# A change to a kernel

A Trainium2 kernel in Tile. Each change is traced through the code before it is run; then its result is given, and at the end why.

## The inputs

From the reference program:

~~~python
D_MODEL = 2048
BATCH = 1
SEQ = 256
DEPTH = 4
N_MIXERS = 3
EPS = 1e-6
BLOCK = 128
NEG_INF = -1e30
N_BUCKETS = 32
MAX_DISTANCE = 128
N_BIAS_HEADS = 32
MEM_LEN = 256
MEM_HEADS = 4
MEM_HEAD_DIM = 256
MEM_WIDTH = MEM_HEADS * MEM_HEAD_DIM
SELF_WIDTH = D_MODEL
BRANCH_WIDTH = SELF_WIDTH + MEM_WIDTH
A_HEADS = 16
A_Q_LORA = 1536
A_KV_LORA = 512
A_NOPE = 128
A_ROPE = 64
A_V = 128
ROPE_THETA = 10000.0
A_IN = A_Q_LORA + A_KV_LORA + A_ROPE + MEM_WIDTH + BRANCH_WIDTH
B_HEADS = N_BIAS_HEADS
B_KV_HEADS = 4
B_HEAD_DIM = 64
IDX_HEADS = 16
IDX_DIM = 64
IDX_TOPK_MAX = 256
B_IN = (B_HEADS * B_HEAD_DIM + 2 * B_KV_HEADS * B_HEAD_DIM + IDX_HEADS * IDX_DIM
        + IDX_DIM + IDX_HEADS + MEM_WIDTH + BRANCH_WIDTH)
C_HEADS = N_BIAS_HEADS
C_KV_HEADS = 4
C_HEAD_DIM = 64
WINDOW = 128
C_IN = C_HEADS * C_HEAD_DIM + 2 * C_KV_HEADS * C_HEAD_DIM + MEM_WIDTH + BRANCH_WIDTH
N_A = (DEPTH + 2) // 3
N_B = (DEPTH + 1) // 3
N_C = DEPTH // 3
_drawn_inputs = setup_inputs
def setup_inputs(seed: int = 0) -> dict:
    key = jax.random.key(seed)
    ks = jax.random.split(key, 16)
    nrm = jax.random.normal
    f32 = jnp.float32
    return {
        "x": nrm(ks[0], (BATCH, SEQ, D_MODEL), f32),
        "mem": nrm(ks[1], (BATCH, MEM_LEN, D_MODEL), f32),
        "norm_in": 1.0 + 0.02 * nrm(ks[2], (DEPTH, D_MODEL), f32),
        "final_norm": 1.0 + 0.02 * nrm(ks[3], (D_MODEL,), f32),
        "mem_norm": 1.0 + 0.02 * nrm(ks[4], (D_MODEL,), f32),
        "rel_bias": 0.2 * nrm(ks[5], (N_BUCKETS, N_BIAS_HEADS), f32),
        "w_in_a": nrm(ks[6], (N_A, D_MODEL, A_IN), f32) * D_MODEL ** -0.5,
        "a_q_norm": 1.0 + 0.02 * nrm(ks[7], (N_A, A_Q_LORA), f32),
        "w_uq": nrm(ks[8], (N_A, A_Q_LORA, A_HEADS * (A_NOPE + A_ROPE)), f32) * A_Q_LORA ** -0.5,
        "a_kv_norm": 1.0 + 0.02 * nrm(ks[9], (N_A, A_KV_LORA), f32),
        "w_ukv": nrm(ks[10], (N_A, A_KV_LORA, A_HEADS * (A_NOPE + A_V)), f32) * A_KV_LORA ** -0.5,
        "w_in_b": nrm(ks[11], (N_B, D_MODEL, B_IN), f32) * D_MODEL ** -0.5,
        "w_in_c": nrm(ks[12], (N_C, D_MODEL, C_IN), f32) * D_MODEL ** -0.5,
        "c_sinks": nrm(ks[13], (N_C, C_HEADS), f32),
        "w_mem_kv": nrm(ks[14], (DEPTH, D_MODEL, 2 * MEM_WIDTH), f32) * D_MODEL ** -0.5,
        "w_out": nrm(ks[15], (DEPTH, BRANCH_WIDTH, D_MODEL), f32) * BRANCH_WIDTH ** -0.5,
    }
def setup_inputs(seed=0):
    import zlib
    import numpy as np
    out = dict(_drawn_inputs(seed))
    spreads = {}
    factors = {'norm_in': 3.601,
     'final_norm': 2.943,
     'mem_norm': 8.0,
     'a_q_norm': 8.0,
     'a_kv_norm': 8.0,
     'c_sinks': 5.247}
    for name, (base, spread) in spreads.items():
        noise = np.random.default_rng([zlib.crc32(name.encode()), seed]).standard_normal(out[name].shape)
        drawn = base * np.exp(spread * noise) if base else spread * noise
        out[name] = __import__('jax').numpy.asarray(drawn.astype(out[name].dtype))
    for name, factor in factors.items():
        out[name] = (out[name] * factor).astype(out[name].dtype)
    return out
~~~

## The kernel

This version passes the check below.

~~~python
import math
from contextlib import ExitStack
import concourse.bass as bass
import concourse.tile as tile
from concourse import mybir
from concourse._compat import with_exitstack
F32 = mybir.dt.float32
F32R = mybir.dt.float32r
I32 = mybir.dt.int32
AF = mybir.ActivationFunctionType
OP = mybir.AluOpType
AX = mybir.AxisListType
P = 128
S = 256
D = 2048
EPS = 1e-6
NEG = -1e30
TAKEN = -3e38
BIG = 3e38
A_QL, A_KVL, A_ROPE, A_NOPE = 1536, 512, 64, 128
MEMW = 1024
ST = 2
N_TAB = 384
PQ, AUX, WR = 5, 3, 5
@with_exitstack
def kernel_body(ctx: ExitStack, tc: tile.TileContext, a: dict, out: bass.AP,
                             kinds=(0, 1, 2, 0)):
    nc = tc.nc
    depth = len(kinds)
    cst = ctx.enter_context(tc.tile_pool(name="cst", bufs=1))
    wp = ctx.enter_context(tc.tile_pool(name="wp", bufs=1))
    act = ctx.enter_context(tc.tile_pool(name="act", bufs=1))
    wk = ctx.enter_context(tc.tile_pool(name="wk", bufs=1))
    ps = ctx.enter_context(tc.tile_pool(name="ps", bufs=1, space=bass.MemoryType.PSUM))
    dr = ctx.enter_context(tc.tile_pool(name="dr", bufs=1, space=bass.MemoryType.DRAM))
    def misc(name, dt=F32):
        return ps.tile([P, 512], dt, name=name, tag="mp", bufs=4)
    def tmp(name, n=512, dt=F32):
        return wk.tile([P, n], dt, name=name, tag=f"t{n}", bufs=3)
    def small(name, n, dt=F32, bufs=None):
        return wk.tile([P, n], dt, name=name, tag=f"s{n}" if bufs is None else name,
                       bufs=bufs or 6)
    def f32(ap):
        return ap.bitcast(F32)
    def part_tile(dt=F32R):
        return wk.tile([P, 512], dt, name="hl", tag="hl", bufs=3)
    def copy_act(o, i, scale=1.0):
        nc.scalar.activation(o, i, AF.Copy, scale=scale)
    def split(hi, lo, src):
        copy_act(hi, src)
        nc.vector.tensor_sub(lo, src, f32(hi))
    x = [cst.tile([P, D], F32, name=f"x{t}") for t in range(2)]
    xin = a["x"].rearrange("b (t p) d -> t p (b d)", p=P)
    min_ = a["mem"].rearrange("b (t p) d -> t p (b d)", p=P)
    ident = cst.tile([P, P], F32, name="ident")
    nc.scalar.dma_start(ident, a["c_ident"])
    rows = cst.tile([P, P], F32, name="rows")
    mrow = []
    def vectors(src, o, n, eng):
        if len(src.shape) == 2:
            src = src.rearrange("l d -> (l d)")
        eng.dma_start(rows[o:o + n, :], src.rearrange("(r c) -> r c", c=P))
    def memory_rows(c):
        q = act.tile([P, 2, 512], F32, name="mrow", tag="pq", bufs=PQ)
        mrow.append(q)
        for t in range(2):
            eng = nc.scalar if t else nc.sync
            eng.dma_start(q[:, t, :], min_[t][:, c * 512:(c + 1) * 512])
    gvec = cst.tile([P, P], F32, name="gvec")
    def vectors_T(o, n):
        gp = misc("gp")
        nc.tensor.transpose(gp[:, :n], rows[o:o + n, :], ident[o:o + n, o:o + n])
        nc.vector.tensor_copy(gvec[:, o:o + n], gp[:, :n])
    memory_rows(0)
    vectors(a["mem_norm"], 0, 16, nc.gpsimd)
    memory_rows(1)
    vectors_T(0, 16)
    warm = small("warm", 2)
    nc.vector.memset(warm, 0.0)
    nc.scalar.activation(warm, warm, AF.Exp)
    identr = cst.tile([P, P], F32R, name="identr")
    nc.vector.tensor_copy(identr, ident)
    ones = cst.tile([P, P], F32, name="ones")
    nc.vector.memset(ones, 1.0)
    caus = cst.tile([P, S], F32, name="caus")
    cos = cst.tile([P, 2, A_ROPE], F32, name="cos")
    sin = cst.tile([P, 2, A_ROPE], F32, name="sin")
    nsink = cst.tile([P, 32], F32, name="nsink")
    def late_constants():
        for c in range(2):
            for t in range(2):
                cs = slice(c * 1024, (c + 1) * 1024)
                nc.sync.dma_start(x[t][:, cs], xin[t][:, cs])
        vectors(a["norm_in"], 64, 64, nc.sync)
        vectors(a["a_q_norm"], 32, 24, nc.sync)
        vectors(a["a_kv_norm"], 56, 8, nc.sync)
        vectors_T(64, 64)
        vectors_T(32, 32)
        tc.keep_in_program_order(nc.gpsimd.dma_start(caus, a["c_caus"]))
        tc.keep_in_program_order(nc.gpsimd.dma_start(cos, a["c_cos"].rearrange("(t p) d -> p t d", p=P)))
        tc.keep_in_program_order(nc.gpsimd.dma_start(sin, a["c_sin"].rearrange("(t p) d -> p t d", p=P)))
        sk = a["c_sinks"]
        tc.keep_in_program_order(nc.gpsimd.dma_start(
            nsink, bass.AP(tensor=sk.tensor, offset=sk.offset, ap=[[0, P], [1, 32]])))
        nc.vector.tensor_scalar(nsink, nsink, -1.0, None, op0=OP.mult)
    flat = [dr.tile([32, N_TAB], F32, name=f"flat{v}") for v in range(2)]
    tabs = [[dr.tile([P, 8, N_TAB], F32, name=f"tab{v}{g}") for g in range(4)] for v in range(2)]
    def bias_table(v):
        oh = wk.tile([32, N_TAB], F32, name="oh", tag="t512", bufs=3)
        nc.gpsimd.dma_start(oh, a["c_onehot"])
        rb = wk.tile([32, 32], F32, name="rb", tag="rb", bufs=1)
        nc.gpsimd.dma_start(rb, a["rel_bias"])
        mk = wk.tile([32, N_TAB], F32, name=f"mk{v}", tag="t512", bufs=3)
        nc.gpsimd.dma_start(mk, a["c_tabmask"][v])
        pt = misc("pt")
        nc.tensor.matmul(pt[:32, :N_TAB], rb, oh, start=True, stop=True)
        tb = act.tile([P, 2, 4, S], F32, name=f"tb{v}", tag="y", bufs=2)[:32, 0, :2, :].rearrange(
            "p a b -> p (a b)")[:, :N_TAB]
        nc.vector.tensor_add(tb, pt[:32, :N_TAB], mk)
        nc.gpsimd.dma_start(flat[v], tb)
    def table_copies(v, g):
        src = bass.AP(tensor=flat[v].tensor, offset=flat[v].offset + g * 8 * N_TAB,
                      ap=[[0, P], [1, 8 * N_TAB]])
        tc.keep_in_program_order(nc.gpsimd.dma_start(tabs[v][g].rearrange("p h n -> p (h n)"), src))
    def rsqrt_mean(dst, ssq, n):
        m = ssq.shape[-1]
        v = small("rv", m)
        nc.vector.tensor_scalar(v, ssq, 1.0 / n, EPS, op0=OP.mult, op1=OP.add)
        i0 = small("ri", m, I32)
        nc.vector.tensor_scalar(i0, v.bitcast(I32), 1, None, op0=OP.arith_shift_right)
        i1 = small("rj", m, I32)
        nc.vector.tensor_scalar(i1, i0, -1.0, float(0x5F3759DF), op0=OP.mult, op1=OP.add)
        y = i1.bitcast(F32)
        for it in range(3):
            u = small("ru", m)
            nc.vector.scalar_tensor_tensor(u, y, -0.5, y, op0=OP.mult, op1=OP.mult)
            w = small("rw", m)
            nc.vector.tensor_mul(w, u, v)
            y2 = dst if it == 2 else small("ry", m)
            nc.vector.scalar_tensor_tensor(y2, w, 1.5, y, op0=OP.add, op1=OP.mult)
            y = y2
    def spread(dst, cols):
        pr = misc("spr")
        for t in range(2):
            dg = wk.tile([P, S], F32, name="dg", tag="z", bufs=3)[:, :P]
            nc.vector.tensor_scalar(dg, ident, cols[:, t:t + 1], None, op0=OP.mult)
            nc.tensor.matmul(pr[:, t * P:(t + 1) * P], ones, dg, start=True, stop=True)
        nc.vector.tensor_copy(dst, pr[:, :S])
    def to_features(dst, t, src, gcol, n=4):
        tp = misc("tp")
        for j in range(n):
            nc.tensor.transpose(tp[:, j * P:(j + 1) * P], src[:, j * P:(j + 1) * P], ident)
        xg = tmp("xg")
        nc.vector.tensor_mul(xg[:, :n * P].rearrange("p (j c) -> p j c", j=n),
                             tp[:, :n * P].rearrange("p (j c) -> p j c", j=n),
                             gvec[:, gcol:gcol + n][:, :, None].to_broadcast([P, n, P]))
        sl = slice(t * P, (t + 1) * P)
        g3 = xg[:, :n * P].rearrange("p (j c) -> p j c", j=n)
        split(dst[:, 0, :n, sl], dst[:, 1, :n, sl], g3)
    def square_sum(col, src):
        junk = tmp("junk")
        nc.scalar.activation(junk[:, :src.shape[-1]], src, AF.Square, accum_out=col)
    def stage(w, k0, m, cols):
        n = cols[1] if len(cols) == 2 else cols[1] * cols[4]
        wr = wp.tile([P, ST * 512], F32, name="wr", tag="wr", bufs=WR)
        src = w[k0 * P:(k0 + m) * P, :].rearrange("(k p) n -> p k n", p=P)
        dst = wr[:, :m * n].rearrange("p (k n) -> p k n", k=m)
        if len(cols) == 2:
            nc.sync.dma_start(dst, src[:, :, cols[0]:cols[0] + n])
        else:
            c0, r, step, off, width = cols
            for k in range(m):
                nc.sync.dma_start(dst[:, k, :].rearrange("p (r c) -> p r c", r=r),
                                  src[:, k, c0:c0 + r * step].rearrange("p (r c) -> p r c", r=r)
                                  [:, :, off:off + width])
        return wr, n
    def parts_of(wr, c0, n):
        wh = wp.tile([P, 512], F32R, name="wh", tag="wh", bufs=3)
        wl = wp.tile([P, 512], F32R, name="wl", tag="wl", bufs=3)
        split(wh[:, :n], wl[:, :n], wr[:, c0:c0 + n])
        return wh, wl
    def rows_by(xt, kts, w, k0, cols, name):
        acc = [ps.tile([P, 512], F32, name=f"acc_{name}{t}", tag="acc", bufs=4) for t in range(2)]
        for s in range(0, kts, ST):
            m = min(ST, kts - s)
            wr, n = stage(w, k0 + s, m, cols)
            for k in range(m):
                wh, wl = parts_of(wr, k * n, n)
                q = xt[(s + k) // 4]
                for t in range(2):
                    xh, xl = (q[:, v, (s + k) % 4, t * P:(t + 1) * P] for v in range(2))
                    first, last = s + k == 0, s + k == kts - 1
                    nc.tensor.matmul(acc[t][:, :n], xh, wh[:, :n], start=first, stop=False)
                    nc.tensor.matmul(acc[t][:, :n], xh, wl[:, :n], start=False, stop=False)
                    nc.tensor.matmul(acc[t][:, :n], xl, wh[:, :n], start=False, stop=last)
        return acc
    def columns_by(xt, kts, w, k0, cols, name):
        acc = [ps.tile([P, 2, S], F32, name=f"acc_{name}{j}", tag="acc", bufs=4) for j in range(2)]
        for s in range(0, kts, 2 * ST):
            m = min(2 * ST, kts - s)
            wr, n = stage(w, k0 + s, m, cols)
            for k2 in range(0, m, 2):
                wh, wl = parts_of(wr, k2 * S, 2 * S)
                for k in range(2):
                    kt = s + k2 + k
                    q = xt[kt // 4]
                    for j in range(2):
                        o = k * S + j * P
                        nc.tensor.matmul(acc[j], wh[:, o:o + P], q[:, :, kt % 4, :],
                                         start=kt == 0, stop=False)
                    for j in range(2):
                        o = k * S + j * P
                        nc.tensor.matmul(acc[j][:, 0, :], wl[:, o:o + P], q[:, 0, kt % 4, :],
                                         start=False, stop=kt == kts - 1)
        return acc
    def total(acc, name="z"):
        z = wk.tile([P, S], F32, name=name, tag="z", bufs=3)
        copy_act(z, acc[:, 1, :])
        nc.vector.tensor_add(z, z, acc[:, 0, :])
        return z
    def head_parts(dst, acc):
        for j in range(2):
            copy_act(dst[:, 0, j, :], acc[j][:, 0, :])
            z = wk.tile([P, S], F32, name="zl", tag="z", bufs=3)
            nc.vector.tensor_sub(z, acc[j][:, 0, :], f32(dst)[:, 0, j, :])
            nc.vector.tensor_add(dst[:, 1, j, :], z, acc[j][:, 1, :])
    class Norm:
        def __init__(self, layer):
            self.layer = layer
            self.ss = small("xss", 8, bufs=2)
            self.at = []
        def chunk(self, c):
            q = act.tile([P, 2, 4, S], F32R, name="xT", tag="xT", bufs=4)
            self.at.append(q)
            for t in range(2):
                src = x[t][:, c * 512:(c + 1) * 512]
                to_features(q, t, src, 64 + self.layer * 16 + c * 4)
                square_sum(self.ss[:, t * 4 + c:t * 4 + c + 1], src)
        def finish(self):
            s2 = small("xs2", 2)
            nc.vector.tensor_reduce(s2, self.ss.rearrange("p (t c) -> p t c", t=2), AX.X, OP.add)
            self.rstd = small("xr", 2, bufs=3)
            rsqrt_mean(self.rstd, s2, D)
            self.eighth = small("x8", 2, bufs=3)
            nc.vector.tensor_scalar(self.eighth, self.rstd, 0.125, None, op0=OP.mult)
            half = small("xh", 2)
            nc.vector.tensor_scalar(half, self.rstd, 0.5, None, op0=OP.mult)
            self.half = wk.tile([P, S], F32, name="half", tag="half", bufs=1)
            spread(self.half, half)
        def col(self, which, t):
            return getattr(self, which)[:, t:t + 1]
    mkT = [[dr.tile([P, 2, 2, S], F32R, name=f"mkT{i}{h}") for h in range(4)] for i in range(depth)]
    mv = [[dr.tile([P, 2, 2, 512], F32R, name=f"mv{i}{p}") for p in range(2)] for i in range(depth)]
    def memory():
        mrstd = cst.tile([P, 2], F32, name="mrstd")
        m16 = cst.tile([P, 2], F32, name="m16")
        mbc = act.tile([P, S], F32, name="mbc", tag="kr", bufs=1)
        mss = small("mss", 8, bufs=2)
        mT = []
        for c in range(4):
            if c < 2:
                memory_rows(c + 2)
            q = act.tile([P, 2, 4, S], F32R, name="mT", tag=f"big{c}")
            mT.append(q)
            for t in range(2):
                to_features(q, t, mrow[c][:, t, :], c * 4)
                square_sum(mss[:, t * 4 + c:t * 4 + c + 1], mrow[c][:, t, :])
        s2 = small("ms2", 2)
        nc.vector.tensor_reduce(s2, mss.rearrange("p (t c) -> p t c", t=2), AX.X, OP.add)
        rsqrt_mean(mrstd, s2, D)
        nc.vector.tensor_scalar(m16, mrstd, 0.0625, None, op0=OP.mult)
        spread(mbc, m16)
        copies = [(v, g) for v in range(2) for g in range(4)]
        for i in range(depth):
            w = a["w_mem_kv"][i]
            for p_ in range(2):
                acc = rows_by(mT, 16, w, 0, (MEMW + p_ * 512, 512), "mv")
                v = [act.tile([P, 2, 512], F32R, name="mv", tag="aux", bufs=AUX) for z in range(2)]
                for t in range(2):
                    sc = mrstd[:, t:t + 1]
                    copy_act(v[0][:, t, :], acc[t], scale=sc)
                    nc.vector.scalar_tensor_tensor(v[1][:, t, :], acc[t], sc, f32(v[0])[:, t, :],
                                                   op0=OP.mult, op1=OP.subtract)
                for z in range(2):
                    nc.gpsimd.dma_start(mv[i][p_][:, z], v[z])
                if i == p_ == 0:
                    late_constants()
                for h in (2 * p_, 2 * p_ + 1):
                    acc = columns_by(mT, 16, w, 0, (h * 256, 256), "mk")
                    kT = act.tile([P, 2, 2, S], F32R, name="mkT", tag="pq", bufs=PQ)
                    for j in range(2):
                        z = total(acc[j])
                        zs = wk.tile([P, S], F32, name="zs", tag="z", bufs=3)
                        nc.vector.tensor_mul(zs, z, mbc)
                        split(kT[:, 0, j, :], kT[:, 1, j, :], zs)
                    nc.gpsimd.dma_start(mkT[i][h], kT)
                step = 2 * i + p_
                if step == 0:
                    for c in range(4):
                        nm.chunk(c)
                    nm.finish()
                    bias_table(0)
                    bias_table(1)
                for c in copies[:2 if step == 1 else 1]:
                    table_copies(*c)
                copies = copies[2 if step == 1 else 1:]
    def transposed(dst, srcs):
        for i0 in range(0, len(srcs), 4):
            i1 = min(len(srcs), i0 + 4)
            tp = misc("tr", F32R)
            for i in range(i0, i1):
                nc.tensor.transpose(tp[:, (i - i0) * P:(i - i0 + 1) * P], srcs[i], identr)
            copy_act(dst(i0, i1), f32(tp)[:, :(i1 - i0) * P].rearrange("p (j c) -> p j c", c=P))
    def gate(nm, w, c0):
        gT = act.tile([P, 4, S], F32, name="gT", tag="gT", bufs=2)
        for h in range(2):
            acc = columns_by(nm.at, 16, w, 0, (c0 + h * S, S), "g")
            for j in range(2):
                z = total(acc[j])
                hz = wk.tile([P, S], F32, name="hz", tag="z", bufs=3)
                nc.vector.tensor_mul(hz, z, nm.half)
                th = wk.tile([P, S], F32, name="th", tag="e", bufs=4)
                nc.scalar.activation(th, hz, AF.Tanh)
                nc.vector.scalar_tensor_tensor(gT[:, 2 * h + j, :], th, 1.0, hz, op0=OP.add, op1=OP.mult)
        return gT
    def gated(y, o, gT, j):
        yt = tmp("yt")
        nc.vector.tensor_mul(yt, o, gT[:, j:j + 2, :].rearrange("p a b -> p (a b)"))
        y3 = yt.rearrange("p (a b) -> p a b", a=2)
        split(y[:, 0, j:j + 2, :], y[:, 1, j:j + 2, :], y3)
    def normalized(e, r, n):
        copy_act(e[:, :n], e[:, :n], scale=r)
    def weights_T(es, blocks):
        tp = misc("ptp")
        for i, (b, k) in enumerate(blocks):
            nc.tensor.transpose(tp[:, i * P:(i + 1) * P], es[b][:, k * P:(k + 1) * P], ident)
        return tp
    def attend(o, v, pT):
        nc.tensor.matmul(o, v[0], pT[:, :S], start=True, stop=False)
        nc.tensor.matmul(o[:, P:], v[1], pT[:, S:S + P], start=False, stop=True)
    def masked_softmax(score, bias, scale=None, nsk=None):
        es = []
        mn, sm = small("mn", 2), small("sm", 2)
        for b in range(2):
            n = (b + 1) * P
            sp = score(b)
            u = wk.tile([P, S], F32, name="u", tag="e", bufs=4)
            bi = bias(b, n)
            if b == 0:
                nc.vector.tensor_add(u[:, :n], sp[:, n:2 * n], bi)
                bi = u[:, :n]
            nc.vector.tensor_tensor_reduce(u[:, :n], sp[:, :n], bi, -1.0,
                                           nsk if nsk is not None else BIG,
                                           op0=OP.add, op1=OP.min, accum_out=mn[:, b:b + 1])
            e = wk.tile([P, S], F32, name="e", tag="e", bufs=4)
            if scale is None:
                nc.scalar.activation(e[:, :n], u[:, :n], AF.Exp, bias=mn[:, b:b + 1], scale=-1.0,
                                     accum_out=sm[:, b:b + 1])
            else:
                ms = small("ms", 2)
                nc.vector.tensor_mul(ms[:, :1], mn[:, b:b + 1], scale[0][:, b:b + 1])
                nc.scalar.activation(e[:, :n], u[:, :n], AF.Exp, bias=ms[:, :1],
                                     scale=scale[1][:, b:b + 1], accum_out=sm[:, b:b + 1])
            es.append(e)
        r = small("rc", 2)
        if nsk is not None:
            d = small("sd", 2)
            nc.vector.tensor_scalar(d, mn, nsk, None, op0=OP.subtract)
            e2 = small("se", 2)
            nc.scalar.activation(e2, d, AF.Exp)
            s3 = small("sa", 2)
            nc.vector.tensor_add(s3, sm, e2)
            nc.vector.reciprocal(r, s3)
        else:
            nc.vector.reciprocal(r, sm)
        for b in range(2):
            normalized(es[b], r[:, b:b + 1], (b + 1) * P)
        return weights_T(es, [(0, 0), (1, 0), (1, 1)])
    def memory_project(nm, i, w, mq0, g0, part):
        kT, qT = [], []
        v = [act.tile([P, 2, 512], F32R, name="mvr", tag="aux", bufs=AUX) for z in range(2)]
        for z in range(2):
            nc.gpsimd.dma_start(v[z], mv[i][part][:, z])
        for h in range(2):
            k = act.tile([P, 2, 2, S], F32R, name="mkr", tag="pq", bufs=PQ)
            nc.gpsimd.dma_start(k, mkT[i][2 * part + h])
            kT.append(k)
            acc = columns_by(nm.at, 16, w, 0, (mq0 + part * 512 + h * 256, 256), "mq")
            q = act.tile([P, 2, 2, S], F32R, name="mqT", tag="pq", bufs=PQ)
            head_parts(q, acc)
            qT.append(q)
        return nm, kT, v, qT, gate(nm, w, g0 + 2048 + part * 512)
    def memory_attend(nm, kT, v, qT, gT):
        y = act.tile([P, 2, 4, S], F32R, name="y", tag="y", bufs=2)
        for h in range(2):
            es = []
            mn, sm = small("mn", 2), small("sm", 2)
            for b in range(2):
                sp = misc("msp")
                qs = slice(b * P, (b + 1) * P)
                seq = [(qT[h][:, u, k, qs], kT[h][:, v_, k, :])
                       for k in range(2) for u, v_ in ((0, 0), (0, 1), (1, 0))]
                for n_, (l, r_) in enumerate(seq):
                    nc.tensor.matmul(sp[:, :S], l, r_, start=n_ == 0, stop=n_ == len(seq) - 1)
                nc.vector.tensor_reduce(mn[:, b:b + 1], sp[:, :S], AX.X, OP.max, negate=True)
                ms = small("ms", 2)
                nc.vector.tensor_mul(ms[:, :1], mn[:, b:b + 1], nm.col("rstd", b))
                e = wk.tile([P, S], F32, name="e", tag="e", bufs=4)
                nc.scalar.activation(e, sp[:, :S], AF.Exp, bias=ms[:, :1], scale=nm.col("rstd", b),
                                     accum_out=sm[:, b:b + 1])
                es.append(e)
            r = small("rc", 2)
            nc.vector.reciprocal(r, sm)
            for b in range(2):
                normalized(es[b], r[:, b:b + 1], S)
            tp = weights_T(es, [(0, 0), (1, 0), (0, 1), (1, 1)])
            pH, pL = (wk.tile([P, 512], F32R, name="pT", tag="pT", bufs=2) for z in range(2))
            split(pH, pL, tp)
            o = misc("mo")
            for j in range(2):
                c = (2 * h + j) * P
                seq = [(v[z][:, t, c:c + P], p_[:, t * S:(t + 1) * S])
                       for t in range(2) for z, p_ in ((0, pH), (0, pL), (1, pH))]
                for n_, (l, r_) in enumerate(seq):
                    nc.tensor.matmul(o[:, j * S:(j + 1) * S], l, r_, start=n_ == 0, stop=n_ == 5)
            gated(y, o, gT, 2 * h)
        return y
    def rope(dst, src, t, n):
        cb = cos[:, t, None, :].to_broadcast([P, n, A_ROPE])
        q = A_ROPE // 2
        rot = wk.tile([P, 4, A_ROPE], F32, name="rot", tag="rot", bufs=1)[:, :n]
        nc.vector.tensor_mul(rot[:, :, :q], src[:, :, q:], sin[:, t, None, :q].to_broadcast([P, n, q]))
        nc.vector.tensor_mul(rot[:, :, q:], src[:, :, :q], sin[:, t, None, q:].to_broadcast([P, n, q]))
        nc.vector.tensor_mul(dst, src, cb)
        nc.vector.tensor_add(dst, dst, rot)
    class Latent:
        def __init__(self, nm, i, j):
            self.nm, self.i, self.j = nm, i, j
            self.w = a["w_in_a"][j]
            self.mq0 = A_QL + A_KVL + A_ROPE
            self.g0 = self.mq0 + MEMW
        def first(self):
            nm, w, j = self.nm, self.w, self.j
            self.cT = [act.tile([P, 2, 4, S], F32R, name=f"cT{c}", tag=f"big{c}")
                       for c in range(4)]
            acc1 = rows_by(nm.at, 16, w, 0, (A_QL, 288), "kva")
            rows_ = act.tile([P, 2, 512], F32, name="ckv", tag="aux", bufs=AUX)
            for t in range(2):
                copy_act(rows_[:, t, :288], acc1[t][:, :288], scale=nm.col("rstd", t))
            acc2 = rows_by(nm.at, 16, w, 0, (A_QL + 288, 288), "kvb")
            ks = small("kss", 2, bufs=2)
            self.kr = act.tile([P, 2, S], F32R, name="kr", tag="kr", bufs=1)
            for t in range(2):
                copy_act(rows_[:, t, 288:], acc2[t][:, :224], scale=nm.col("rstd", t))
                square_sum(ks[:, t:t + 1], rows_[:, t, :])
                raw = wk.tile([P, S], F32, name="krw", tag="z", bufs=3)
                copy_act(raw[:, :A_ROPE], acc2[t][:, 224:288], scale=nm.col("rstd", t))
                kr = wk.tile([P, 1, A_ROPE], F32, name="krr", tag="krr", bufs=1)
                rope(kr, raw[:, None, :A_ROPE], t, 1)
                hl = wk.tile([P, 2, 2, A_ROPE], F32R, name="krh", tag="krh", bufs=1)
                for d in range(2):
                    split(hl[:, 0, d, :], hl[:, 1, d, :], kr[:, 0, :])
                transposed(lambda i0, i1: self.kr[:, i0:i1, t * P:(t + 1) * P],
                           [hl[:, v_].rearrange("p a b -> p (a b)") for v_ in range(2)])
            kvr = small("kvr", 2, bufs=3)
            rsqrt_mean(kvr, ks, A_KVL)
            for t in range(2):
                copy_act(rows_[:, t, :], rows_[:, t, :], scale=kvr[:, t:t + 1])
                to_features(self.cT[3], t, rows_[:, t, :], 56 + j * 4)
            sq = wk.tile([P, S], F32, name="cqs", tag="sco0", bufs=1)
            for c in range(6):
                acc = columns_by(nm.at, 16, w, 0, (c * 256, 256), "cq")
                for m in range(2):
                    n = 2 * c + m
                    z = total(acc[m])
                    s1 = sq if n == 0 else wk.tile([P, S], F32, name="cq1", tag="e", bufs=4)
                    nc.scalar.activation(s1, z, AF.Square)
                    if n:
                        nc.vector.tensor_add(sq, sq, s1)
                    gc = gvec[:, 32 + j * 12 + n:33 + j * 12 + n]
                    hi, lo = (self.cT[n // 4][:, v, n % 4, :] for v in range(2))
                    copy_act(hi, z, scale=gc)
                    nc.vector.scalar_tensor_tensor(lo, z, gc, f32(hi), op0=OP.mult, op1=OP.subtract)
            pr = misc("cqp")
            for t in range(2):
                nc.tensor.matmul(pr[:, t:t + 1], sq[:, t * P:(t + 1) * P], ones[:, :1], start=True, stop=True)
            s1 = small("cs1", 2)
            nc.vector.tensor_mul(s1, pr[:, :2], nm.rstd)
            s2 = small("cs2", 2)
            nc.vector.tensor_mul(s2, s1, nm.rstd)
            qn = small("qr", 2)
            rsqrt_mean(qn, s2, A_QL)
            qr = small("qx", 2)
            nc.vector.tensor_mul(qr, qn, nm.rstd)
            self.scale = small("qs", 2, bufs=2), small("qsn", 2, bufs=2)
            for z, sg in zip(self.scale, (1.0, -1.0)):
                nc.vector.tensor_scalar(z, qr, sg * (A_NOPE + A_ROPE) ** -0.5, None, op0=OP.mult)
        def project(self, g):
            j = self.j
            wq, wkv = a["w_uq"][j], a["w_ukv"][j]
            qn, kn = [], []
            qr = act.tile([P, 4, S], F32R, name="qrT", tag="aux", bufs=AUX)
            v = act.tile([P, 2, 512], F32, name="va", tag="aux", bufs=AUX)
            acc = rows_by(self.cT[:3], 12, wq, 0, (g * 768, 4, 192, A_NOPE, A_ROPE), "qr")
            for t in range(2):
                rr = wk.tile([P, 4, A_ROPE], F32, name="qrr", tag="z", bufs=3)
                rope(rr, acc[t][:, :S].rearrange("p (h d) -> p h d", h=4), t, 4)
                rs = wk.tile([P, 4, 2, A_ROPE], F32R, name="qrs", tag="qrs", bufs=1)
                split(rs[:, :, 0, :], rs[:, :, 1, :], rr)
                transposed(lambda i0, i1: qr[:, i0:i1, t * P:(t + 1) * P],
                           [rs[:, h].rearrange("p a b -> p (a b)") for h in range(4)])
            for half in range(2):
                acc = columns_by(self.cT[:3], 12, wq, 0, (g * 768 + half * 384, 2, 192, 0, A_NOPE), "qn")
                q = act.tile([P, 2, 2, S], F32R, name="qn", tag="pq", bufs=PQ)
                head_parts(q, acc)
                qn.append(q)
            for half in range(2):
                acc = columns_by(self.cT[3:], 4, wkv, 0, (g * 1024 + half * 512, 2, 256, 0, A_NOPE), "kn")
                k = act.tile([P, 2, 2, S], F32R, name="kn", tag="pq", bufs=PQ)
                head_parts(k, acc)
                kn.append(k)
            acc = rows_by(self.cT[3:], 4, wkv, 0, (g * 1024, 4, 256, A_NOPE, A_NOPE), "va")
            for t in range(2):
                copy_act(v[:, t, :], acc[t])
            return qn, qr, kn, v, gate(self.nm, self.w, self.g0 + g * 512)
        def attend(self, qn, qr, kn, v, gT):
            y = act.tile([P, 2, 4, S], F32R, name="y", tag="y", bufs=2)
            for h in range(4):
                def score(b):
                    sp = misc("sp")
                    qs = slice(b * P, (b + 1) * P)
                    q, k, z = qn[h // 2], kn[h // 2], h % 2
                    if b == 0:
                        seq = [(q[:, 0, z, qs], k[:, :, z, :P]), (q[:, 1, z, qs], k[:, :, z, :P]),
                               (qr[:, h, qs], self.kr[:, :, :P])]
                    else:
                        seq = [(q[:, 0, z, qs], k[:, 0, z, :]), (q[:, 0, z, qs], k[:, 1, z, :]),
                               (q[:, 1, z, qs], k[:, 0, z, :]),
                               (qr[:, h, qs], self.kr[:, 0, :]), (qr[:, h, qs], self.kr[:, 1, :])]
                    for n_, (l, r_) in enumerate(seq):
                        nc.tensor.matmul(sp[:, :S], l, r_, start=n_ == 0, stop=n_ == len(seq) - 1)
                    return sp
                tp = masked_softmax(score, lambda b, n: caus[:, S - n:], self.scale)
                pT = wk.tile([P, 512], F32, name="pT", tag="pT", bufs=2)
                copy_act(pT[:, :3 * P], tp[:, :3 * P])
                if h % 2 == 0:
                    o = misc("o")
                attend(o[:, (h % 2) * S:(h % 2 + 1) * S],
                       [v[:, t, h * P:(h + 1) * P] for t in range(2)], pT)
                if h % 2 == 1:
                    gated(y, o, gT, h - 1)
            return y
    class Grouped:
        def __init__(self, nm, i, sparse):
            self.nm, self.i, self.sparse = nm, i, sparse
            self.w = a["w_in_b"][0] if sparse else a["w_in_c"][0]
            self.kv0 = 2048
            self.mq0 = 2560 + (1104 if sparse else 0)
            self.g0 = self.mq0 + MEMW
        def first(self):
            nm, w = self.nm, self.w
            acc = rows_by(nm.at, 16, w, 0, (self.kv0, 512), "kv")
            self.k = act.tile([P, 4, 2, S], F32R, name="kd", tag="big0")
            vs = act.tile([P, 4, S], F32, name="vs", tag="aux", bufs=AUX)
            self.v, self.sel = vs[:, :2, :], vs[:, 2:, :]
            for t in range(2):
                sc = nm.col("rstd", t)
                self.dup(lambda i0, i1: self.k.rearrange("p g v s -> p (g v) s")
                         [:, i0:i1, t * P:(t + 1) * P], acc[t][:, :S], sc, 4)
                copy_act(self.v[:, t, :], acc[t][:, S:], scale=sc)
            if self.sparse:
                self.select()
            self.vz = [act.tile([P, 2, 9 * 64], F32R, name="vz", tag=f"big{1 + z}") for z in range(2)]
            for z in range(2):
                nc.gpsimd.memset(f32(self.vz[z]), 0.0)
            for t in range(2):
                hi, lo = (self.vz[z][:, t, 64:].rearrange("p (g c) -> p g c", c=P)[:, :, :64] for z in range(2))
                split(hi, lo, self.v[:, t, :].rearrange("p (g c) -> p g c", c=64))
        def dup(self, dst, src, sc, n):
            s3 = src.rearrange("p (g d) -> p g d", g=n)
            for g0 in range(0, n, 2):
                m = min(2, n - g0)
                hl = part_tile()[:].rearrange("p (g v e d) -> p g v e d", g=2, v=2, e=2)
                for d in range(2):
                    copy_act(hl[:, :m, 0, d, :], s3[:, g0:g0 + m], scale=sc)
                    nc.vector.scalar_tensor_tensor(hl[:, :m, 1, d, :], s3[:, g0:g0 + m], sc,
                                                   f32(hl)[:, :m, 0, d, :], op0=OP.mult, op1=OP.subtract)
                transposed(lambda i0, i1: dst(2 * g0 + i0, 2 * g0 + i1),
                           [hl[:, g, v].rearrange("p a b -> p (a b)")
                            for g in range(m) for v in range(2)])
        def stacked(self, dst, src, sc, n):
            s3 = src.rearrange("p (g d) -> p g d", g=n)
            for g0 in range(0, n, 4):
                hl = part_tile()[:].rearrange("p (g v d) -> p g v d", g=4, v=2)
                copy_act(hl[:, :, 0, :], s3[:, g0:g0 + 4], scale=sc)
                nc.vector.scalar_tensor_tensor(hl[:, :, 1, :], s3[:, g0:g0 + 4], sc, f32(hl)[:, :, 0, :],
                                               op0=OP.mult, op1=OP.subtract)
                transposed(lambda i0, i1: dst(g0 + i0, g0 + i1),
                           [hl[:, g].rearrange("p a b -> p (a b)") for g in range(4)])
        def select(self):
            nm, w = self.nm, self.w
            iqT = [act.tile([P, 8, S], F32R, name="iqT", tag=f"big{1 + z}") for z in range(2)]
            ikd = act.tile([P, 2, S], F32R, name="ikd", tag="kr", bufs=1)
            iw = small("iw", 32, bufs=2)
            h0 = 0
            for n in (8, 4, 4):
                cols = n * 64 + (80 if h0 == 12 else 0)
                acc = rows_by(nm.at, 16, w, 0, (2560 + h0 * 64, cols), "iq")
                for t in range(2):
                    sc = nm.col("rstd", t)
                    sl = slice(t * P, (t + 1) * P)
                    self.stacked(lambda i0, i1: iqT[h0 // 8][:, h0 % 8 + i0:h0 % 8 + i1, sl],
                                 acc[t][:, :n * 64], sc, n)
                    if h0 == 12:
                        self.dup(lambda i0, i1: ikd[:, i0:i1, sl], acc[t][:, 256:320], sc, 1)
                        copy_act(iw[:, t * 16:(t + 1) * 16], acc[t][:, 320:336], scale=sc)
                h0 += n
            nc.vector.tensor_scalar(iw, iw, 0.25, None, op0=OP.mult)
            for b in range(2):
                n = (b + 1) * P
                sco = [wk.tile([P, S], F32, name=f"sco{z}", tag=f"sco{z}", bufs=1) for z in range(2)]
                cur = 0
                for h in range(16):
                    sp = misc("isp")
                    for v in range(2):
                        nc.tensor.matmul(sp[:, :S], iqT[h // 8][:, h % 8, b * P:(b + 1) * P], ikd[:, v, :],
                                         start=v == 0, stop=v == 1)
                    rl = wk.tile([P, S], F32, name="rl", tag="e", bufs=4)
                    nc.scalar.activation(rl[:, :n], sp[:, :n], AF.Relu, scale=0.125)
                    c = iw[:, b * 16 + h:b * 16 + h + 1]
                    if h == 0:
                        nc.vector.tensor_scalar(sco[0][:, :n], rl[:, :n], c, None, op0=OP.mult)
                    else:
                        nc.vector.scalar_tensor_tensor(sco[1 - cur][:, :n], rl[:, :n], c,
                                                       sco[cur][:, :n], op0=OP.mult, op1=OP.add)
                        cur = 1 - cur
                nc.vector.tensor_add(sco[1 - cur][:, :n], sco[cur][:, :n], caus[:, S - n:])
                cur = 1 - cur
                for it in range(8):
                    m8 = small("m8", 8)
                    nc.vector.max(m8, sco[cur][:, :n])
                    nc.vector.match_replace(sco[1 - cur][:, :n], m8, sco[cur][:, :n], TAKEN)
                    cur = 1 - cur
                nc.vector.tensor_scalar(self.sel[:, b, :n], sco[cur][:, :n], -2e38, NEG,
                                        op0=OP.is_gt, op1=OP.mult)
        def project(self, g):
            nm = self.nm
            acc = rows_by(nm.at, 16, self.w, 0, (g * 512, 512), "q")
            q = [act.tile([P, 4, S], F32R, name="qS", tag="pq", bufs=PQ) for z in range(2)]
            for t in range(2):
                self.stacked(lambda i0, i1: q[i0 // 4][:, :, t * P:(t + 1) * P], acc[t],
                             nm.col("eighth", t), 8)
            bm = act.tile([P, 8, S], F32, name="bm", tag="big3")
            tab = tabs[0 if self.sparse else 1][g]
            nc.gpsimd.dma_start(bm, bass.AP(tensor=tab.tensor, offset=tab.offset + 127,
                                            ap=[[8 * N_TAB - 1, P], [N_TAB, 8], [1, S]]))
            return g, q, bm, gate(nm, self.w, self.g0 + g * 512)
        def attend(self, g, q, bm, gT):
            y = act.tile([P, 2, 4, S], F32R, name="y", tag="y", bufs=2)
            for h in range(8):
                def score(b):
                    sp = misc("sp")
                    qb = q[h // 4][:, h % 4, b * P:(b + 1) * P]
                    if b == 0:
                        nc.tensor.matmul(sp[:, :S], qb, self.k[:, g, :, :P], start=True, stop=True)
                    else:
                        for v in range(2):
                            nc.tensor.matmul(sp[:, :S], qb, self.k[:, g, v, :],
                                             start=v == 0, stop=v == 1)
                    return sp
                def bias(b, n):
                    bh = bm[:, h, S - n:]
                    if not self.sparse:
                        return bh
                    bs = wk.tile([P, S], F32, name="bs", tag="e", bufs=4)
                    nc.vector.tensor_add(bs[:, :n], bh, self.sel[:, b, :n])
                    return bs[:, :n]
                nsk = None if self.sparse else nsink[:, g * 8 + h:g * 8 + h + 1]
                tp = masked_softmax(score, bias, None, nsk)
                pH, pL = wk.tile([P, 512], F32R, name="pT", tag="pT", bufs=2), part_tile()
                split(pH[:, :3 * P], pL[:, :3 * P], tp[:, :3 * P])
                if h % 4 == 0:
                    o = misc("o")
                c0 = (h // 2 % 2) * S
                v0 = g * P + (64 if h % 2 == 0 else 0)
                for t in range(2):
                    ks = slice(t * S, t * S + S - t * P)
                    for n_, (z, p_) in enumerate(((0, pH), (0, pL), (1, pH))):
                        nc.tensor.matmul(o[:, c0 + t * P:c0 + S], self.vz[z][:, t, v0:v0 + P], p_[:, ks],
                                         start=h % 2 == t == n_ == 0, stop=h % 2 == t == 1 and n_ == 2)
                if h % 4 == 3:
                    gated(y, o, gT, (h // 4) * 2)
            return y
    nm = Norm(0)
    memory()
    for i in range(depth):
        kind = kinds[i]
        mixer = Latent(nm, i, kinds[:i].count(0)) if kind == 0 else Grouped(nm, i, kind == 1)
        mixer.first()
        nxt = Norm(i + 1) if i + 1 < depth else None
        def w_out(part, y, last):
            for c in range(4):
                acc = rows_by([y], 4, a["w_out"][i], part * 4, (c * 512, 512), "wo")
                for t in range(2):
                    xs = x[t][:, c * 512:(c + 1) * 512]
                    nc.vector.tensor_add(xs, xs, acc[t])
                if last and nxt is not None:
                    nxt.chunk(c)
                if last and nxt is None:
                    for t in range(2):
                        xs = x[t][:, c * 512:(c + 1) * 512]
                        square_sum(f4[:, t * 4 + c:t * 4 + c + 1], xs)
                        nc.vector.tensor_mul(xg[t][:, c * 512:(c + 1) * 512], xs, fg[:, c * 512:(c + 1) * 512])
        if nxt is None:
            f4 = small("fs4", 8, bufs=1)
        pending = None
        order = [4, 0, 1, 2, 3, 5]
        for n_, part in enumerate(order):
            if part >= 4:
                y = memory_attend(*memory_project(nm, i, mixer.w, mixer.mq0, mixer.g0, part - 4))
            else:
                y = mixer.attend(*mixer.project(part))
            if pending is not None:
                w_out(*pending, False)
            pending = (part, y)
        if nxt is None:
            fg = act.tile([P, D], F32, name="fg", tag="big2")
            fn = a["final_norm"]
            nc.gpsimd.dma_start(fg, bass.AP(tensor=fn.tensor, offset=fn.offset, ap=[[0, P], [1, D]]))
            xg = [act.tile([P, D], F32, name="xg", tag=f"big{t}") for t in range(2)]
        w_out(*pending, True)
        if nxt is not None:
            nxt.finish()
            nm = nxt
    ss = small("fss", 2)
    nc.vector.tensor_reduce(ss, f4.rearrange("p (t c) -> p t c", t=2), AX.X, OP.add)
    fr = small("fr", 2)
    rsqrt_mean(fr, ss, D)
    ov = out.rearrange("b (t p) d -> t p (b d)", p=P)
    for c in range(2):
        for t in range(2):
            cs = slice(c * 1024, (c + 1) * 1024)
            if t == 0:
                nc.vector.tensor_scalar(xg[t][:, cs], xg[t][:, cs], fr[:, t:t + 1], None, op0=OP.mult)
                nc.sync.dma_start(ov[t][:, cs], xg[t][:, cs])
            else:
                copy_act(xg[t][:, cs], xg[t][:, cs], scale=fr[:, t:t + 1])
                nc.scalar.dma_start(ov[t][:, cs], xg[t][:, cs])
def _constants():
    import numpy as np
    f = np.float32
    ident = np.eye(P, dtype=f)
    rel = np.maximum(255 - np.arange(N_TAB), 0)
    nf = np.maximum(rel, 1).astype(f)
    large = 16 + (np.log(nf / f(16)) / f(math.log(8.0)) * f(16)).astype(np.int32)
    bucket = np.where(rel < 16, rel, np.minimum(large, 31))
    onehot = (bucket[None, :] == np.arange(32)[:, None]).astype(f)
    r = 255 - np.arange(N_TAB)
    m0 = np.where(r < 0, f(NEG), f(0))
    m1 = np.where((r < 0) | (r >= 128), f(NEG), f(0))
    tabmask = np.stack([np.broadcast_to(m, (32, N_TAB)) for m in (m0, m1)]).astype(f)
    q, k = np.arange(P)[:, None], np.arange(S)[None, :]
    caus = np.where(k > q + P, f(NEG), f(0)).astype(f)
    inv = f(1.0) / (f(10000.0) ** (np.arange(0, A_ROPE, 2, dtype=f) / f(A_ROPE)))
    ang = np.arange(S, dtype=f)[:, None] * inv[None, :].astype(f)
    c, s = np.cos(ang).astype(f), np.sin(ang).astype(f)
    return {"c_ident": ident, "c_onehot": onehot, "c_tabmask": tabmask, "c_caus": caus,
            "c_cos": np.concatenate([c, c], 1), "c_sin": np.concatenate([-s, s], 1)}
_INS = ["x", "mem", "norm_in", "final_norm", "mem_norm", "rel_bias", "w_in_a", "a_q_norm", "w_uq",
        "a_kv_norm", "w_ukv", "w_in_b", "w_in_c", "c_sinks", "w_mem_kv", "w_out"]
def kernel(**inputs):
    import numpy as _np
    import concourse.bacc as _bacc
    import concourse.tile as _tile
    from concourse import mybir as _mybir
    from concourse.bass_utils import run_bass_kernel_spmd as _run
    nc = _bacc.Bacc("TRN2", target_bir_lowering=False, num_devices=1)
    arrays, args = {}, {}
    for name, v in [(n, inputs[n]) for n in _INS] + list(_constants().items()):
        v = _np.ascontiguousarray(v)
        arrays[f"in_{name}_dram"] = v
        args[name] = nc.dram_tensor(f"in_{name}_dram", v.shape, _mybir.dt.from_np(v.dtype),
                                    kind="ExternalInput").ap()
    out = nc.dram_tensor("out_0_dram", (1, S, D), _mybir.dt.float32, kind="ExternalOutput").ap()
    with _tile.TileContext(nc, schedule_with_timeline_sim=True) as tc:
        kernel_body(tc, args, out)
    r = _run(nc, [arrays], core_ids=[0])
    return r.results[0]["out_0_dram"]
~~~

## The check

Each version is built for the chip and then run in the instruction-level simulator with its race detector on. The run must end, and the outputs must be finite and agree with the reference within bounds. A version can fail by a data race, a semaphore race, a deadlock, NaN or inf, wrong values, a read of memory that it has not written, or a refusal by the build. The simulator fills memory that was never written with NaN and refuses most reads of bytes that still belong to an earlier tile. Tile gives a tile its slot at its first write; tiles of one tag take their slots in the order in which the code first writes them, while other ready work may be reordered; a deadlock over slots is found when the kernel is built.

## Change 1, to the kernel above

~~~diff
--- before.py
+++ after.py
@@ -21,7 +21,7 @@
 MEMW = 1024
 ST = 2
 N_TAB = 384
-PQ, AUX, WR = 5, 3, 5
+PQ, AUX, WR = 5, 5, 5
 @with_exitstack
 def kernel_body(ctx: ExitStack, tc: tile.TileContext, a: dict, out: bass.AP,
                              kinds=(0, 1, 2, 0)):
@@ -495,20 +495,22 @@
             self.scale = small("qs", 2, bufs=2), small("qsn", 2, bufs=2)
             for z, sg in zip(self.scale, (1.0, -1.0)):
                 nc.vector.tensor_scalar(z, qr, sg * (A_NOPE + A_ROPE) ** -0.5, None, op0=OP.mult)
+        def rotary(self, g):
+            self.qr = [act.tile([P, 4, S], F32R, name="qrT", tag="aux", bufs=AUX) for z in range(2)]
+            acc = rows_by(self.cT[:3], 12, a["w_uq"][self.j], 0, (g * 768, 8, 192, A_NOPE, A_ROPE), "qr")
+            for t in range(2):
+                for z in range(2):
+                    rr = wk.tile([P, 4, A_ROPE], F32, name="qrr", tag="z", bufs=3)
+                    rope(rr, acc[t][:, z * S:(z + 1) * S].rearrange("p (h d) -> p h d", h=4), t, 4)
+                    rs = wk.tile([P, 4, 2, A_ROPE], F32R, name="qrs", tag="qrs", bufs=1)
+                    split(rs[:, :, 0, :], rs[:, :, 1, :], rr)
+                    transposed(lambda i0, i1: self.qr[z][:, i0:i1, t * P:(t + 1) * P],
+                               [rs[:, h].rearrange("p a b -> p (a b)") for h in range(4)])
         def project(self, g):
             j = self.j
             wq, wkv = a["w_uq"][j], a["w_ukv"][j]
             qn, kn = [], []
-            qr = act.tile([P, 4, S], F32R, name="qrT", tag="aux", bufs=AUX)
             v = act.tile([P, 2, 512], F32, name="va", tag="aux", bufs=AUX)
-            acc = rows_by(self.cT[:3], 12, wq, 0, (g * 768, 4, 192, A_NOPE, A_ROPE), "qr")
-            for t in range(2):
-                rr = wk.tile([P, 4, A_ROPE], F32, name="qrr", tag="z", bufs=3)
-                rope(rr, acc[t][:, :S].rearrange("p (h d) -> p h d", h=4), t, 4)
-                rs = wk.tile([P, 4, 2, A_ROPE], F32R, name="qrs", tag="qrs", bufs=1)
-                split(rs[:, :, 0, :], rs[:, :, 1, :], rr)
-                transposed(lambda i0, i1: qr[:, i0:i1, t * P:(t + 1) * P],
-                           [rs[:, h].rearrange("p a b -> p (a b)") for h in range(4)])
             for half in range(2):
                 acc = columns_by(self.cT[:3], 12, wq, 0, (g * 768 + half * 384, 2, 192, 0, A_NOPE), "qn")
                 q = act.tile([P, 2, 2, S], F32R, name="qn", tag="pq", bufs=PQ)
@@ -522,7 +524,9 @@
             acc = rows_by(self.cT[3:], 4, wkv, 0, (g * 1024, 4, 256, A_NOPE, A_NOPE), "va")
             for t in range(2):
                 copy_act(v[:, t, :], acc[t])
-            return qn, qr, kn, v, gate(self.nm, self.w, self.g0 + g * 512)
+            if g % 2 == 0:
+                self.rotary(g)
+            return qn, self.qr[g % 2], kn, v, gate(self.nm, self.w, self.g0 + g * 512)
         def attend(self, qn, qr, kn, v, gT):
             y = act.tile([P, 2, 4, S], F32R, name="y", tag="y", bufs=2)
             for h in range(4):
@@ -774,7 +778,8 @@
     import concourse.tile as _tile
     from concourse import mybir as _mybir
     from concourse.bass_utils import run_bass_kernel_spmd as _run
-    nc = _bacc.Bacc("TRN2", target_bir_lowering=False, num_devices=1)
+    nc = _bacc.Bacc("TRN2", target_bir_lowering=False, num_devices=1,
+                     dynamic_dma_scratch_size=8192)
     arrays, args = {}, {}
     for name, v in [(n, inputs[n]) for n in _INS] + list(_constants().items()):
         v = _np.ascontiguousarray(v)
~~~

### Trace

**Step 1. The hunks.**
- `PQ, AUX, WR = 5, 5, 5`: tag `aux` in pool `act` grows from 3 to 5 slots.
- New method `rotary(g)`: two `qrT` tiles on `aux`, one `rows_by` with columns `(g * 768, 8, 192, A_NOPE, A_ROPE)`, then `rope`, `split` and `transposed` over t and z. It uses tags `acc`, `mp`, `z`, `rot`, `qrs`, `wr`, `wh`, `wl`.
- `project`: the per-group `qr` tile and its pass are removed. `va` becomes the first `aux` tile.
- End of `project`: `if g % 2 == 0: self.rotary(g)`, and `self.qr[g % 2]` is returned.
- `Bacc(...)`: `dynamic_dma_scratch_size=8192`.

**Step 2. SBUF space, in bytes per partition.** The largest `aux` tile is 2·512·4 = 4096, so the growth is 8192. Do the pools still fit?
- `cst`: x 16384; ident, rows, gvec, identr, ones 2560; caus 1024; cos and sin 1024; nsink 128; two [P,2] tiles about 64. Sum 21184.
- `wp`: wr 5·4096 = 20480; wh and wl 3·2048 each = 12288. Sum 32768.
- `act`: pq 20480; aux 20480; y 16384; kr 2048; big0..3 32768; xT 32768; gT 8192. Sum 133120.
- `wk`: t512 6144; rb 128; z 3072; half 1024; e 4096; pT 4096; hl 6144; rot 1024; krr 256; krh 1024; qrs 2048; sco0/1 2048; the small tags about 1280 with 32-byte padding. Sum 32384.

The total is 219456. The Trainium skill's SBUF page gives 224 KiB active per partition, less 16 KiB of descriptor scratch: 212992. The old total, 211264, fits there. The new one would not, but an 8192-byte scratch leaves about 221,000, so about 1,600 bytes remain, the same margin as before. The two edits cancel exactly, provided the parameter is per partition, which the earlier fit under a 16 KiB carveout is consistent with.

**Step 3. Is a halved scratch too small for the Pool queue's DMAs?** The Trainium skill's DMA page puts the SWDGE rings in that carveout, with 16-byte descriptors, tx and rx each on 16 partitions. The DMA with most runs issued from `nc.gpsimd` is the `bm` load: 128 partitions × 8 rows of 256 floats, 1024 runs, or about 64 plus one per engine per side. One partition's 8192 bytes hold 512 descriptors. `table_copies` has 128 rows of 12288 bytes; even cut at 4 KiB that is 384 pieces, 24 per engine. The `mv`, `mkT`, `mvr` and `mkr` transfers have 128 rows of 4 KiB. All stay far below the ring size. How the library paces several queued DMAs is not among the printed lines.

**Step 4. Column arithmetic of the widened pass.** `stage` takes `n = cols[1] * cols[4]` = 8·64 = 512. With `ST` = 2, m = 2 uses `wr[:, :1024]`, exactly the tile. The source slice is `c0:c0 + 1536`; g = 0 gives 0..1536, and g = 2 gives 1536..3072, with `w_uq` 16·192 = 3072 wide. Within each 192 the slice 128..192 is taken. g = 1 and g = 3 never call it. kts = 12 gives s = 0, 2, ..., 10, and `xt[(s + k) // 4]` reaches index 2 of three. `parts_of(wr, k * n, n)` reads 0..512 and 512..1024 into [P,512] tiles. The matmul output `acc[t][:, :512]` is 2048 bytes, one bank, with one `start` per bank at s + k = 0 and the last at 11, so the accumulation group is sound.

**Step 5. Which heads land where?** Accumulator column r·64 + d belongs to head 4g + r. For z = 0, `acc[t][:, 0:256]` is heads 4g..4g+3; for z = 1, columns 256..512 are heads 4g+4..4g+7, which is group g + 1. `self.qr[g % 2]` gives group 0 → z 0, 1 → z 1, 2 → z 0 of the second pair, 3 → z 1. `attend` indexes `qr[:, h, qs]` with h in 0..3, matching. Scaling is untouched: old and new feed raw `cT[:3]` products and apply `self.scale` later.

**Step 6. Late binding of z and t in the lambda.** `transposed(lambda i0, i1: self.qr[z][...])` calls `dst(i0, i1)` inside the same call, before z advances. The four sources give one batch, i0 = 0, i1 = 4. For t = 0, 1 all of `[:, 0:4, 0:256]` of each tile is written, so every byte `attend` reads has been written. `rope` reads one PSUM operand and one SBUF operand per VectorE instruction; `rr` is 4·64·4 = 1024 bytes, equal to a `z` slot.

**Step 7. Name and lifetime of `self.qr`.** `project(1)` returns tiles written by `project(0)`, since `order = [4, 0, 1, 2, 3, 5]` runs 0 before 1. `project(2)` rebinds the list only after `attend` for part 1 has been emitted; the handles were passed by value. Each layer makes its own `Latent`, so layer 3 starts at part 0 again.

**Step 8. Can the `aux` slots lock?** First writes in order: mvr, mvr (part 4), va0, qr0, qr1, va1, va2, qr0', qr1', va3, mvr, mvr (part 5). With five slots in turn, the first five fill them. va1 takes mvr's slot, free after part 4's attend; va2 the other. qr0' needs va0's slot (free after attend 0), qr1' needs qr0's (attend 0), va3 needs qr1's (attend 1). Part 5's pair needs va1 and va2, free after attends 1 and 2. Each awaited reader is written earlier in the code than the waiting writer and depends on none of it. If any free slot may be taken, waits only shrink. `v` is written by `copy_act` before `rotary`, matching creation order. `ckv` dies in `first`; the grouped layers hold `vs` plus two `mvr`, 3 of 5.

**Step 9. Other tags in the moved pass.** `acc` has 4 slots: va's pair is drained by `copy_act` before the rotary pair is drained, and the gate's pairs follow. `qrs` and `rot`, one buffer each, are reused four times, each use read by the transposes or the add just before. `pq` still holds two qn and two kn at once, unchanged. Tile adds the semaphores for these dependencies, so no hand-written wait was removed.

**Step 10. Weighing.** No printed line gives a wrong head, an unwritten read or a slot cycle. The riskiest new access is part 1's read of `self.qr[1]`, written in the previous project; it is closed by `self.qr[z][:, i0:i1, t * P:(t + 1) * P]` covering both t and z. The residual risk is the 8 KiB scratch paired with a margin of about 1,600 bytes. The forecast is a pass.

Verdict before the run: it passes the check (chance of passing: 87 in 100).

### Result

The version passed the check. It also gave the right result on a Trainium2 chip.

## Why change 1 passed

A near version deadlocked:

~~~text
DeadlockException: Deadlock detected!
Tile bm_13806 (needed by I-13807, InstDMACopy from kernel.py::659) is waiting for a slot of tag 'big3' of pool 'act' (bufs=1); all of that tag's slots are held by bm_12836.
Tile mvr_12025 (needed by I-12027, InstDMACopy from kernel.py::383) is waiting for a slot of tag 'aux' of pool 'act' (bufs=2); all of that tag's slots are held by mvr_12024, vs_11089.
Tile vz_17837 (needed by I-17839, InstMemset from kernel.py::579) is waiting for a slot of tag 'big1' of pool 'act' (bufs=1); all of that tag's slots are held by vz_12015.
[cut]
~~~

From that version to this one:

~~~diff
--- before.py
+++ after.py
@@ -22,5 +22,5 @@
 ST = 2
 N_TAB = 384
-PQ, AUX, WR = 5, 2, 5
+PQ, AUX, WR = 5, 5, 5
 @with_exitstack
 def kernel_body(ctx: ExitStack, tc: tile.TileContext, a: dict, out: bass.AP,
@@ -497,5 +497,5 @@
                 nc.vector.tensor_scalar(z, qr, sg * (A_NOPE + A_ROPE) ** -0.5, None, op0=OP.mult)
         def rotary(self, g):
-            self.qr = [act.tile([P, 4, S], F32R, name="qrT", tag="qrT", bufs=3) for z in range(2)]
+            self.qr = [act.tile([P, 4, S], F32R, name="qrT", tag="aux", bufs=AUX) for z in range(2)]
             acc = rows_by(self.cT[:3], 12, a["w_uq"][self.j], 0, (g * 768, 8, 192, A_NOPE, A_ROPE), "qr")
             for t in range(2):
~~~

The place that could most easily have broken is tag `aux` in the sparse layer. `self.v, self.sel = vs[:, :2, :], vs[:, 2:, :]` puts the selection mask in the `vs` tile, and `nc.vector.tensor_add(bs[:, :n], bh, self.sel[:, b, :n])` reads it in every group's `attend`. So `vs` stays live to the end of part 3, while `memory_project` for part 4 writes two `mvr` tiles together. That layer needs three slots at once, and `PQ, AUX, WR = 5, 5, 5` gives five.

The near version had two. Its message shows them held by `mvr_12024` and `vs_11089`, with `mvr_12025` waiting: part 4 cannot go on without its second `mvr`, and `vs` is not released before attends that come after part 4, whose `pT` and `y` tiles follow part 4's in first-write order. The `big3` and `big1` lines are likely knock-on waits.

The rule is in code and message together: tiles that must be live at the same time must not outnumber their tag's slots.

The near version spent the same bytes, 2 slots of `aux` plus 3 of `qrT`, 4096 each. Merging the tags shares those five. In the latent layers the merged order also closes, since each reused slot's last reader stands earlier in the code. The build deadlock left no program for a chip.

The trace in hindsight. The forecast was right. Step 8 decided it: "the grouped layers hold `vs` plus two `mvr`, 3 of 5" is exactly the count the near version broke, though it does not say that `self.sel` keeps `vs` live through all four groups. For the window layer the count is one too high: `if not self.sparse:` returns `bh` without reading `self.sel`, so `vs` is last read in `first`. Step 6 is false in "one PSUM operand and one SBUF operand per VectorE instruction": the closing `nc.vector.tensor_add(dst, dst, rot)` reads two SBUF operands; no instruction of `rope` reads two from PSUM, so the conclusion stands. The sums of step 2 recount to 219456 bytes, with about 1,600 left. Step 3 rested in part on left-out library lines about paced DMAs, and step 2 on the scratch being counted per partition; the build, the simulator and the chip run show that this kernel fits and runs with the halved scratch, not how the library counts or paces it.

To carry over. When a change resizes a Tile tag or moves tiles onto it, count for each layer kind the tiles live at once, including one kept alive by a slice stored on an object, as `self.sel` keeps `vs`.
